# A change to a kernel

A Trainium2 kernel in Tile. Each change is traced through the code before it is run; then its result is given, and at the end why.

## The inputs

From the reference program:

~~~python
D_MODEL = 1024
BATCH = 1
SEQ = 512
DEPTH = 2
D_MIX = D_MODEL
FOX_HEADS = 8
FOX_HEAD_DIM = 64
FOX_WIDTH = FOX_HEADS * FOX_HEAD_DIM
Q_BLOCK = 128
S5_WIDTH = D_MIX - FOX_WIDTH
S5_GROUP = 16
S5_GROUPS = S5_WIDTH // S5_GROUP
S5_STATE = 64
EVEN_IN = 3 * FOX_WIDTH + FOX_HEADS + S5_WIDTH
MLSTM_HEADS = 8
MLSTM_HEAD_DIM = D_MIX // MLSTM_HEADS
MLSTM_CHUNK = 64
CONV_WIDTH = 4
ODD_IN = 4 * D_MIX + 2 * MLSTM_HEADS
N_GROUPS = 4
EXPERTS_PER_GROUP = 4
N_EXPERTS = N_GROUPS * EXPERTS_PER_GROUP
EXPERT_TOP_K = 2
D_EXPERT = 256
DN_ALPHA = (2 * DEPTH) ** 0.25
DN_BETA = (8 * DEPTH) ** -0.25
N_EVEN = (DEPTH + 1) // 2
N_ODD = DEPTH // 2
LN_EPS = 1e-5
kernel_name = 'fox_s5_mlstm_hmoe_deepnorm_trunk'
~~~

The reference program's inputs, by name, type and shape:

~~~text
x: float32 [1, 512, 1024]
ln_g: float32 [2, 2, 1024]
ln_b: float32 [2, 2, 1024]
even_w_in: float32 [1, 1024, 2056]
fox_f_bias: float32 [1, 8]
s5_a_re: float32 [1, 32, 64]
s5_a_im: float32 [1, 32, 64]
s5_log_dt: float32 [1, 32]
s5_b_re: float32 [1, 32, 64, 16]
s5_b_im: float32 [1, 32, 64, 16]
s5_c_re: float32 [1, 32, 16, 64]
s5_c_im: float32 [1, 32, 16, 64]
s5_d: float32 [1, 32, 16]
s5_w_glu: float32 [1, 512, 512]
s5_b_glu: float32 [1, 512]
even_w_out: float32 [1, 1024, 1024]
odd_w_in: float32 [1, 1024, 4112]
mlstm_conv_w: float32 [1, 4, 2048]
mlstm_conv_b: float32 [1, 2048]
mlstm_i_bias: float32 [1, 8]
mlstm_f_bias: float32 [1, 8]
odd_w_out: float32 [1, 1024, 1024]
moe_w_group: float32 [2, 1024, 4]
moe_b_group: float32 [2, 4]
moe_w_expert: float32 [2, 4, 1024, 4]
moe_b_expert: float32 [2, 4, 4]
moe_w_gate: float32 [2, 16, 1024, 256]
moe_w_up: float32 [2, 16, 1024, 256]
moe_w_down: float32 [2, 16, 256, 1024]
~~~

## The kernel

This version passes the check below. Parts that the changes do not touch are left out, as marked.

~~~python
from contextlib import ExitStack
import numpy as np
import concourse.bass as bass
import concourse.tile as tile
from concourse import mybir
from concourse.masks import make_identity
F32 = mybir.dt.float32
F32R = mybir.dt.float32r
BF16 = mybir.dt.bfloat16
I32 = mybir.dt.int32
AF = mybir.ActivationFunctionType
ALU = mybir.AluOpType
AX = mybir.AxisListType
PSUM = bass.MemoryType.PSUM
DRAM = bass.MemoryType.DRAM
ALPHA = 4.0 ** 0.25
EPS = 1e-5
MAGIC = 12582912.0
LOG2E = 1.4426950408889634
TWO_PI = 6.283185307179586
S5_AT = 1, 1, 2
QK_AT = 1, 3
NLAST = 2
def _f(x):
    return float(np.float32(x))
def _parts(value, bits):
    out = []
    rest = value
    for b in bits[:-1]:
        m = np.floor(np.log2(abs(rest)))
        q = 2.0 ** (b - 1 - m)
        p = np.round(rest * q) / q
        out.append(float(p))
        rest -= p
    out.append(_f(rest))
    return out
LN2_P = _parts(0.6931471805599453, (12, 24))
PI2_P = _parts(TWO_PI, (9, 9, 24))
class Trunk:
    def __init__(self, ctx, tc, I, out, dbg=None, stop=None):
        self.tc, self.nc, self.I, self.out = tc, tc.nc, I, out
        self.dbg = dbg or {}
        self.stop = stop
        self.piece_i = 0
# ... lines 45 to 47 left out
        def pool(name, bufs=1, **kw):
            return ctx.enter_context(tc.tile_pool(name=name, bufs=bufs, **kw))
        self.cp = pool("const")
        self.sp = pool("data")
        self.ps = pool("psum", space=PSUM)
        self.dr = pool("dram", space=DRAM)
        self.consts()
    BUFS = {"raw": 1, "raw2": 1, "wh": 2, "wl": 2, "x8": 4, "ca": 2, "s2": 9, "a": 9,
            "t": 5, "pt": 8, "xr": 4}
    def t(self, tag, shape, dtype=F32):
        self.n += 1
        return self.sp.tile(shape, dtype, tag=tag, bufs=self.BUFS[tag], name=f"{tag}_{self.n}")
    def sm(self, tag, shape, dtype=F32, bufs=2):
        self.n += 1
        return self.sp.tile(shape, dtype, tag=tag, bufs=bufs, name=f"{tag}_{self.n}")
    def p(self, tag, shape, dtype=F32):
        self.n += 1
        return self.ps.tile(shape, dtype, tag=tag, bufs=2,
                            name=f"{tag}_{self.n}")
    def D(self, name, ap):
        if name in self.dbg:
            self.nc.sync.dma_start(self.dbg[name], ap)
    def consts(self):
        nc, cp, I = self.nc, self.cp, self.I
        self.s5prm = cp.tile([128, 3, 32], F32, name="s5prm")
        nc.gpsimd.dma_start(self.s5prm, I["s5p"])
        self.ident = cp.tile([128, 128], F32, name="ident")
        make_identity(nc, self.ident)
        self.identb = cp.tile([128, 128], BF16, name="identb")
        nc.vector.tensor_copy(self.identb, self.ident)
        mf = self.t("t", [128, 128])
        nc.gpsimd.memset(mf, 0.0)
        nc.gpsimd.affine_select(mf, mf, pattern=[[-1, 128]], compare_op=ALU.is_ge,
                                fill=-1e30, base=0, channel_multiplier=1)
        self.maskqk = cp.tile([128, 128], BF16, name="maskqk")
        nc.vector.tensor_copy(self.maskqk, mf)
        mg = self.t("t", [128, 128])
        nc.gpsimd.memset(mg, 0.0)
        nc.gpsimd.affine_select(mg, mg, pattern=[[1, 128]], compare_op=ALU.is_ge,
                                fill=-1e30, base=0, channel_multiplier=-1)
        self.maskjt = cp.tile([128, 128], BF16, name="maskjt")
        nc.vector.tensor_copy(self.maskjt, mg)
# ... lines 90 to 93 left out
        self.tri = cp.tile([128, 128], BF16, name="tri")
        nc.vector.tensor_copy(self.tri, tr)
        self.onesb = cp.tile([128, 128], BF16, name="onesb")
# ... lines 97 to 103 left out
        self.sel = cp.tile([128, 2, 8], F32R, name="sel")
        nc.vector.tensor_copy(self.sel, sl)
        self.onesr = cp.tile([128, 1], F32R, name="onesr")
        nc.vector.tensor_copy(self.onesr, self.onesb[:, 0:1])
        self.ones = cp.tile([128, 1], F32, name="ones")
        nc.gpsimd.memset(self.ones, 1.0)
        self.nhalf = cp.tile([128, 1], F32, name="nhalf")
        nc.gpsimd.memset(self.nhalf, -0.5)
        self.sgn2 = cp.tile([128, 1], F32, name="sgn2")
        nc.gpsimd.memset(self.sgn2[0:64], 1.0)
        nc.gpsimd.memset(self.sgn2[64:128], -1.0)
        self.low = cp.tile([128, 5, 4, 4], BF16, name="low")
# ... lines 116 to 118 left out
        self.eoff = cp.tile([128, 16], F32, name="eoff")
        nc.gpsimd.iota(self.eoff, pattern=[[1, 16]], base=0, channel_multiplier=0,
                       allow_small_or_imprecise_dtypes=True)
        self.rover = cp.tile([128, 4], F32, name="rover")
        nc.gpsimd.iota(self.rover, pattern=[[128, 4]], base=2048, channel_multiplier=1,
                       allow_small_or_imprecise_dtypes=True)
        self.rgap = cp.tile([128, 4], F32, name="rgap")
        nc.vector.tensor_scalar(self.rgap, self.rover, -1.0, 2560.0, op0=ALU.mult, op1=ALU.add)
        self.iota1 = cp.tile([128, 128], F32, name="iota1")
        nc.gpsimd.iota(self.iota1, pattern=[[1, 128]], base=1, channel_multiplier=0,
                       allow_small_or_imprecise_dtypes=True)
        self.yd = self.dr.tile([2561, 1024], F32, name="yd")
        self.yo = [self.dr.tile([6145, 512], F32, name=f"yo{i}") for i in range(2)]
        self.cd = self.dr.tile([8192, 16], F32, name="cd")
        self.co = self.dr.tile([8192, 16], F32, name="co")
        self.xr = [None] * 4
    def router_consts(self):
        nc, cp = self.nc, self.cp
        rw = self.t("t", [128, 2, 8, 20])
        nc.gpsimd.dma_start(rw, self.I["rw"].rearrange("p l (k j) -> p l k j", k=8))
# ... lines 139 to 142 left out
        self.rw = cp.tile([128, 2, 8, 20], F32, name="rw")
        self.rs = cp.tile([128, 2, 20], F32, name="rs")
        self.rb = cp.tile([128, 2, 20], F32, name="rb")
# ... lines 146 to 152 left out
        ps = self.p("sm", [128, 2, 2, 20])
# ... lines 154 to 157 left out
    def zero_rows(self, i):
# ... lines 159 to 167 left out
        nc.sync.dma_start(own[:, 2 * i:2 * i + 2, :], z[:, None, :].to_broadcast([128, 2, 512]))
        last = self.yd[0:2048, :].rearrange("(p e) (h d) -> p (e h) d", p=128, h=2)[:, 32 - 2 * NLAST:, :]
        if i < NLAST:
            nc.sync.dma_start(last[:, 2 * i:2 * i + 2, :], z[:, None, :].to_broadcast([128, 2, 512]))
    def split(self, h, l, src, scale=None, eng=None):
        nc = self.nc
        if scale is None:
            a = nc.scalar.copy(h, src)
            b = (eng or nc.vector).tensor_sub(l, src, h.bitcast(F32))
            return a, b
        else:
            nc.scalar.activation(h, src, AF.Copy, scale=scale)
            nc.vector.scalar_tensor_tensor(l, src, scale, h.bitcast(F32),
                                           op0=ALU.mult, op1=ALU.subtract)
    def prefetch(self, shape, *a, **kw):
        self.ahead.append(self.load_piece(shape, *a, fresh=True, **kw))
    def load_piece(self, shape, htag="wh", ltag="wl", rtag="raw", eng=None, fresh=False, chunks=None, at=None, deps=None):
        nc = self.nc
        if self.ahead and not fresh:
            return self.ahead.pop(0)
        src = self.I["w"][self.piece_i if at is None else at]
        self.piece_i += at is None
        if rtag == "a":
            n = shape[1] // 2
            raws = [self.t("a", [128, 1024]) for _ in range(2)]
            for i, raw in enumerate(raws):
                nc.sync.dma_start(raw, src[:, i * 1024:(i + 1) * 1024])
            h = self.t(htag, shape, F32R)
            l = self.t(ltag, shape, F32R)
            for i, raw in enumerate(raws):
                cs = np.s_[:, i * n:(i + 1) * n, :]
                self.split(h[cs], l[cs], raw.rearrange("p (a b) -> p a b", a=n), eng=eng)
            return h, l
        raw = self.t(rtag, [128, 2048])
        h = self.t(htag, shape, F32R)
        l = self.t(ltag, shape, F32R)
        rv = raw.rearrange("p (a b) -> p a b", a=shape[1])
        if chunks is None:
            nc.sync.dma_start(raw, src)
            for ins, d in zip(self.split(h, l, rv, eng=eng), deps or ()):
                self.after(ins, [d])
        else:
            sv = src.rearrange("p (a b) -> p a b", a=shape[1])
            n = shape[1] // 4
            for c in range(4):
                cs = np.s_[:, c * n:(c + 1) * n, :]
                nc.sync.dma_start(rv[cs], sv[cs])
                chunks(c)
                self.split(h[cs], l[cs], rv[cs])
        return h, l
    def mm3(self, ps, a, b, first, last, ai, bi):
        nc = self.nc
        aH, aL = a
        bH, bL = b
        nc.tensor.matmul(ps, lhsT=aH[ai], rhs=bH[bi], start=first, stop=False)
        nc.tensor.matmul(ps, lhsT=aH[ai], rhs=bL[bi], start=False, stop=False)
        nc.tensor.matmul(ps, lhsT=aL[ai], rhs=bH[bi], start=False, stop=last)
    def load_ln(self, i):
        nc = self.nc
        g = self.t("a", [128, 1024])
        nc.sync.dma_start(g, self.I["ln"][2 * i:2 * i + 1, :].to_broadcast([128, 1024]))
        b = self.t("a", [128, 1024])
        nc.sync.dma_start(b, self.I["ln"][2 * i + 1:2 * i + 2, :].to_broadcast([128, 1024]))
        return g, b
    def rstd(self, ve):
        rs = self.sm("lnrs", [128, 1])
        self.last_pow = self.nc.gpsimd.tensor_tensor(rs, ve, self.nhalf, op=ALU.pow)
        return rs
    def ln_stats(self, y):
        V = self.nc.vector
        st = self.sm("lnst", [128, 2, 6])
        for i in range(2):
            V.bn_stats(st[:, i, :], y[:, i * 512:(i + 1) * 512])
        mv = self.sm("lnmv", [128, 2])
        V.bn_aggr(mv, st)
        ve = self.sm("lnve", [128, 1])
        V.tensor_scalar(ve, mv[:, 1:2], EPS, None, op0=ALU.add)
        return mv[:, 0:1], self.rstd(ve)
    def ln_apply(self, y, gb, mu, rs):
        V = self.nc.vector
        g, b = gb
        V.scalar_tensor_tensor(y, y, mu, g, op0=ALU.subtract, op1=ALU.mult)
        V.scalar_tensor_tensor(y, y, rs, b, op0=ALU.mult, op1=ALU.add)
    def ln_sums(self, y, s, gb):
        nc = self.nc
        V = nc.vector
        g, b = gb
        mu = self.sm("lnmu", [128, 1], bufs=4)
        V.tensor_scalar(mu, s[:, 0:1], s[:, 1:2], -1.0 / 1024, op0=ALU.add, op1=ALU.mult)
        yield
        q = self.sm("lns", [128, 1], bufs=4)
        junk = self.t("t", [128, 1024], BF16)
        self.last_act = nc.scalar.activation(junk, y, AF.Square, bias=mu, accum_out=q)
        V.scalar_tensor_tensor(y, y, mu, g, op0=ALU.add, op1=ALU.mult)
        ve = self.sm("lnve", [128, 1])
        V.tensor_scalar(ve, q, 1.0 / 1024, EPS, op0=ALU.mult, op1=ALU.add)
        rs = self.rstd(ve)
        yield
        self.last_ln = V.scalar_tensor_tensor(y, y, rs, b, op0=ALU.mult, op1=ALU.add)
        yield
    def proj_T(self, w, cols, x):
        ps = self.p("pj", [128, 512])
        for k in range(8):
            self.mm3(ps, w, (x[k // 4][0], x[k // 4][1]), k == 0, k == 7,
                     np.s_[:, k, cols], np.s_[:, k % 4, :])
        return ps
    def proj_tok(self, x, evac, eng=None):
        w = self.load_piece([128, 8, 256], eng=eng)
        for tp in range(2):
            ps = self.p("pj", [128, 2, 256])
            for i in range(2):
                tb = 2 * tp + i
                for k in range(8):
                    self.mm3(ps[:, i, :], x[k // 4], w, k == 0, k == 7,
                             np.s_[:, k % 4, tb * 128:(tb + 1) * 128], np.s_[:, k, :])
            evac(tp, ps)
            yield
    def gate_rows(self, w, x, m):
        ps = self.p("sm", [m, 512])
        for k in range(8):
            self.mm3(ps, w, x[k // 4], k == 0, k == 7, np.s_[:, k, :], np.s_[:, k % 4, :])
        return ps
    def small_w(self, name, m):
        nc = self.nc
        raw = self.t("t", [128, 8 * 40])
        nc.sync.dma_start(raw[:, :8 * m], self.I[name])
        h = self.t("pt", [128, 8, 40], F32R)
        l = self.t("pt", [128, 8, 40], F32R)
        self.split(h[:, :, :m], l[:, :, :m], raw[:, :8 * m].rearrange("p (a b) -> p a b", a=8))
        return h[:, :, :m], l[:, :, :m]
    def log_sigmoid(self, z):
        nc = self.nc
        ab = self.t("t", [8, 512])
        nc.vector.scalar_tensor_tensor(ab, z, -1.0, z, op0=ALU.mult, op1=ALU.min)
        e = self.t("t", [8, 512])
        nc.scalar.activation(e, ab, AF.Exp)
        ln = self.t("t", [8, 512])
        nc.scalar.activation(ln, e, AF.Ln, bias=1.0)
        nc.vector.scalar_tensor_tensor(z, z, 0.0, ln, op0=ALU.min, op1=ALU.subtract)
        return z
    def row_pair(self, src, name):
        nc = self.nc
        r = self.t("t", [128, 512], F32R)
        nc.gpsimd.memset(r.bitcast(F32), 0.0)
        nc.scalar.activation(r[0:8], src, AF.Copy, scale=-1.0)
        nc.vector.scalar_tensor_tensor(r[32:40], src, -1.0, r[0:8].bitcast(F32),
                                       op0=ALU.mult, op1=ALU.subtract)
        return r
    def mixer0(self):
        nc = self.nc
        x = [(self.t("x8", [128, 4, 512], F32R), self.t("x8", [128, 4, 512], F32R)) for _ in range(2)]
        raw = [self.t("ca", [128, 4, 512]) for _ in range(2)]
        def load_x(c):
            for i in (2 * c, 2 * c + 1):
                q, k = i // 4, i % 4
                nc.sync.dma_start(raw[q][:, k, :], self.I["xT"][q][:, k, :])
                sp = self.split(x[q][0][:, k, :], x[q][1][:, k, :], raw[q][:, k, :])
                if i == 0:
                    self.first_x = sp[1]
        ud = [self.dr.tile([8, 128, 64], F32, name=f"ud{b}") for b in range(4)]
# ... lines 328 to 354 left out
            def evac_v(tp, ps):
                vt = self.t("a", [128, 2, 2, 256], F32R)
                self.split(vt[:, 0], vt[:, 1], ps)
                vv.append(vt)
# ... lines 359 to 383 left out
    def fox_pair(self, pr, x, v, cneg):
# ... lines 385 to 391 left out
        for hh in range(2):
# ... lines 393 to 395 left out
            P = []
# ... lines 397 to 427 left out
    def s5_tmp(self, shape=(128, 32), dtype=F32):
        return self.sm("s5t", list(shape), dtype, bufs=11)
    def s5_exp(self, x, deps=()):
        nc, T = self.nc, self.s5_tmp
        xc = T()
# ... lines 433 to 456 left out
    def s5_params(self):
        nc, I, T, cp = self.nc, self.I, self.s5_tmp, self.cp
        V = nc.vector
        prm = self.s5prm
        are, aim, ldt = prm[:, 0, :], prm[:, 1, :], prm[:, 2, :]
        box, at = self.t("raw2", [128, 2048]), [0]
        def keep(n=None):
            m = 32 * (n or 1)
            at[0] += m
            v = box[:, at[0] - m:at[0]]
            return v if n is None else v.rearrange("p (a b) -> p a b", a=n)
# ... lines 468 to 470 left out
        V.tensor_tensor(ad, are, dt, op=ALU.mult)
        ph = T()
        V.tensor_tensor(ph, aim, dt, op=ALU.mult)
# ... lines 474 to 476 left out
        V.tensor_scalar(n, n, MAGIC, None, op0=ALU.subtract)
# ... lines 478 to 480 left out
        V.tensor_scalar(x, ph, 0.5, None, op0=ALU.mult)
        x2 = T()
        V.tensor_tensor(x2, x, x, op=ALU.mult)
# ... lines 484 to 486 left out
        def horner(coefs):
            q = T()
            V.tensor_scalar(q, x2, coefs[-1], None, op0=ALU.mult)
            for c in coefs[-2:0:-1]:
                V.scalar_tensor_tensor(q, q, c, x2, op0=ALU.add, op1=ALU.mult)
            return q
# ... lines 493 to 495 left out
        V.scalar_tensor_tensor(sh, sq, 1.0, x, op0=ALU.add, op1=ALU.mult)
        ch = T()
        V.tensor_scalar(ch, cq, 1.0, None, op0=ALU.add)
        co = T()
        V.tensor_tensor(co, sh, sh, op=ALU.mult)
        V.tensor_scalar(co, co, -2.0, 1.0, op0=ALU.mult, op1=ALU.add)
        si = T()
        V.scalar_tensor_tensor(si, sh, 2.0, ch, op0=ALU.mult, op1=ALU.mult)
        ss = T()
        V.tensor_scalar(ss, si, sgn2, -1.0, op0=ALU.mult, op1=ALU.mult)
        PR, PI = keep(9), keep(9)
# ... lines 507 to 511 left out
        V.tensor_tensor(lim, mag, si, op=ALU.mult)
# ... lines 513 to 515 left out
        V.tensor_tensor(den, are, are, op=ALU.mult)
        d2 = T()
        V.tensor_tensor(d2, aim, aim, op=ALU.mult)
        V.tensor_tensor(den, den, d2, op=ALU.add)
        V.reciprocal(den, den)
        ZR, ZI = keep(), keep()
        a1, a2 = T(), T()
        V.tensor_tensor(a1, num, are, op=ALU.mult)
        V.tensor_tensor(a2, lim, aim, op=ALU.mult)
        V.tensor_tensor(a1, a1, a2, op=ALU.add)
        V.tensor_tensor(ZR, a1, den, op=ALU.mult)
        V.tensor_tensor(a1, lim, are, op=ALU.mult)
        V.tensor_tensor(a2, num, aim, op=ALU.mult)
        V.tensor_tensor(a1, a1, a2, op=ALU.subtract)
        V.scalar_tensor_tensor(ZI, a1, sgn2, den, op0=ALU.mult, op1=ALU.mult)
# ... lines 531 to 547 left out
        V.tensor_tensor(R8, mag, mag, op=ALU.mult)
        V.tensor_tensor(R8, R8, R8, op=ALU.mult)
        V.tensor_tensor(R8, R8, R8, op=ALU.mult)
# ... lines 551 to 558 left out
        CS = []
        for i in range(2):
            C_, S_ = keep(9), keep(9)
# ... lines 562 to 574 left out
    def s5_batch(self, b, ud):
        nc, I, s5 = self.nc, self.I, self.s5
        V, G = nc.vector, nc.gpsimd
        E = V if b == 0 else G
# ... lines 579 to 594 left out
        def outer(out, tr, ti, m1, m2):
            sh = [128, 4, 8, 16]
            for h in range(2):
                g4 = slice(h * 4, h * 4 + 4)
                o = out[:, g4]
                t2 = self.t("pt", sh)
                E.tensor_tensor(o, tr[:, :, g4].rearrange("p s g -> p g s")[:, :, :, None].to_broadcast(sh),
                                m1[:, g4, None, :].to_broadcast(sh), op=ALU.mult)
                V.tensor_tensor(t2, ti[:, :, g4].rearrange("p s g -> p g s")[:, :, :, None].to_broadcast(sh),
                                m2[:, g4, None, :].to_broadcast(sh), op=ALU.mult)
                V.tensor_tensor(o, o, t2, op=ALU.add)
        def rows(x):
            return x.rearrange("p g s c -> p g (s c)")
# ... lines 608 to 610 left out
        WT = self.t("xr", [128, 8, 128])
# ... lines 612 to 616 left out
        CP = self.t("xr", [128, 8, 8, 16])
# ... lines 618 to 622 left out
        TT = self.t("xr", [128, 8, 128])
        last = G.memset(TT, 0.0)
        for q in range(2):
# ... lines 626 to 630 left out
            KT = self.t("pt", [16, 4, 128])
# ... lines 632 to 635 left out
        U = self.t("s2", [128, 8, 64])
        nc.sync.dma_start(U, ud.rearrange("s (c g) j -> (s c) g j", g=8))
        C = self.t("s2", [128, 8, 64])
        S = self.t("s2", [128, 8, 64])
# ... lines 640 to 646 left out
        self.after(G.tensor_tensor(v4(t1), lo(c0), hi(c1), op=ALU.mult), [last] if b == 0 else [])
# ... lines 648 to 659 left out
        V.tensor_tensor(t1, C, bp, op=ALU.mult)
        V.tensor_tensor(t2, S, sw, op=ALU.mult)
        V.tensor_tensor(t1, t1, t2, op=ALU.subtract)
# ... lines 663 to 667 left out
        XH = self.t("s2", [128, 8, 64])
        G.memset(XH[:, :, 0:1], 0.0)
        V.tensor_tensor(t1, C, t2, op=ALU.mult)
        V.tensor_tensor(sw, S, sw, op=ALU.mult)
# ... lines 672 to 678 left out
        yd = self.dr.tile([8, 128, 64], F32, name=f"yd5_{b}")
# ... lines 680 to 686 left out
        V.tensor_scalar(q, q, 0.044715, 1.0, op0=ALU.mult, op1=ALU.add)
        G.tensor_tensor(q, q, yt, op=ALU.mult)
        nc.scalar.activation(q, q, AF.Tanh, scale=0.7978845608028654)
        V.scalar_tensor_tensor(yt, q, 1.0, yt, op0=ALU.add, op1=ALU.mult)
# ... lines 691 to 698 left out
        self.after(nc.vector.tensor_scalar(bg, bg, 0.5, None, op0=ALU.mult), [dep])
# ... lines 700 to 718 left out
    def after(self, ins, deps):
        for d in deps:
            self.tc.add_manual_dep(ins.ins, d.ins.name, mybir.DependencyInfo(
                mybir.DependencyClass.NoSync, mybir.DependencyReason.DATA), reason="slot order")
    def out_proj(self, cat, xsrc, lnid, deps):
        nc = self.nc
        W = []
# ... lines 726 to 734 left out
        for tb in range(4):
# ... lines 736 to 753 left out
            for n in range(2):
                tp = self.p("tp", [128, 4, 128])
                for k in range(4):
                    nc.tensor.transpose(tp[:, k, :], y[:, (4 * n + k) * 128:(4 * n + k + 1) * 128], self.ident)
                yT = self.t("s2", [128, 4, 128])
                nc.scalar.copy(yT[:, 0:2], tp[:, 0:2])
# ... lines 760 to 766 left out
            self.route(tb, lnid // 2, gb, lT, mu, rs, first)
        self.D(f"x1_{lnid}", self.xr[0])
    def route(self, tb, layer, gb, lT, mu, rs, first):
        nc = self.nc
        V = nc.vector
        x = self.xr[tb]
        self.flush()
        lp = self.p("sm", [128, 20])
        nc.tensor.transpose(lp, lT, self.ident[0:20, 0:20])
        for _ in first:
            pass
        xs = (self.t("a", [128, 1024], F32R), self.t("a", [128, 1024], F32R))
        lg = self.sm("rlg", [128, 5, 4])
        lf = lg.rearrange("p a b -> p (a b)")
# ... lines 781 to 788 left out
        V.tensor_tensor(gt, lj, li, op=ALU.is_gt)
        V.tensor_tensor(eq, lj, li, op=ALU.is_equal)
        V.tensor_tensor(eq, eq, self.low, op=ALU.mult)
        V.tensor_tensor(gt, gt, eq, op=ALU.add)
        rk = self.sm("rrk", [128, 5, 4])
        V.tensor_reduce(rk, gt, axis=AX.X, op=ALU.add)
        mx = self.sm("rmx", [128, 5])
        V.tensor_reduce(mx, lg, axis=AX.X, op=ALU.max)
# ... lines 797 to 805 left out
        V.tensor_copy(selb, sel.rearrange("p a b -> p (a b)"))
        spl = self.split(xs[0], xs[1], x)
        if tb == 0:
            self.selbs, self.cm, self.xs, self.ses = [], [], [], []
            self.rows = self.sm("rrow", [128, 4, 2])
            self.pos = self.sm("rpos", [128, 4, 2], I32)
        self.selbs.append(selb)
        self.xs.append(xs)
        cnt = self.p("sm", [128, 16])
        for i in range(tb + 1):
            nc.tensor.matmul(cnt, lhsT=self.tri if i == tb else self.onesb, rhs=self.selbs[i],
                             start=i == 0, stop=i == tb)
        s16 = sel.rearrange("p a b -> p (a b)")
        cm = self.sm("rcm", [128, 16], bufs=8)
        cmi = V.scalar_tensor_tensor(cm, cnt, 1.0, s16, op0=ALU.add, op1=ALU.mult)
        self.routed = spl[0], cmi
        self.cm.append(cm)
        v = self.sm("rv", [128, 16])
        V.scalar_tensor_tensor(v, cnt, 16.0, self.eoff, op0=ALU.mult, op1=ALU.add)
        sv = self.sm("rsv", [128, 16])
        rows = self.rows[:, tb]
        ssum = self.sm("rss", [128, 1])
        V.scalar_tensor_tensor(sv, v, 1.0, s16, op0=ALU.mult, op1=ALU.mult, accum_out=ssum)
        V.tensor_reduce(rows[:, 0:1], sv, axis=AX.X, op=ALU.max)
        V.tensor_tensor(rows[:, 1:2], ssum, rows[:, 0:1], op=ALU.subtract)
        pos = self.pos[:, tb]
        V.tensor_copy(pos, rows)
        gs = self.sm("rgsum", [128, 1])
        V.tensor_reduce(gs, ex[:, 0, :], axis=AX.X, op=ALU.add)
        se = self.sm("rse", [128, 16], bufs=5)
        self.ses.append(se)
        es = self.sm("res", [128, 1])
        V.scalar_tensor_tensor(se, ex[:, 1:5, :].rearrange("p a b -> p (a b)"), 1.0, s16,
                               op0=ALU.mult, op1=ALU.mult, accum_out=es)
        V.tensor_tensor(es, es, gs, op=ALU.mult)
        V.reciprocal(es, es)
        V.tensor_scalar(se, se, es, None, op0=ALU.mult)
        def scatter(r, deps=False):
            ins = nc.gpsimd.indirect_dma_start(
                out=self.cd[:, :], out_offset=bass.IndirectOffsetOnAxis(ap=pos[:, r:r + 1], axis=0),
                in_=se, in_offset=None)
            if deps:
                self.after(ins, [self.last_pow])
        for r in range(2):
            if tb < 2 or tb == 2 and r == 0:
                scatter(r)
            else:
                self.later.append(lambda r=r: scatter(r, tb < 3))
        if tb == 3:
# ... lines 855 to 860 left out
    def flush(self):
        for f in self.later:
            f()
        self.later = []
    def sources(self):
        V = self.nc.vector
        T = lambda dt=F32: self.sm("rsr", [128, 4, 2], dt, bufs=4)
        rows, d, last, e = self.rows, T(), T(), T(I32)
        V.tensor_scalar(e, self.pos, 15, None, op0=ALU.bitwise_and)
        V.tensor_scalar(last, e, 15.5 - NLAST, None, op0=ALU.is_ge)
        V.scalar_tensor_tensor(last, rows, 2047.5, last, op0=ALU.is_lt, op1=ALU.mult)
        V.tensor_copy(d[:, :, 0], self.rover)
        V.scalar_tensor_tensor(d[:, :, 1], rows[:, :, 0], 2047.5, self.rgap, op0=ALU.is_ge, op1=ALU.mult)
        V.tensor_tensor(d[:, :, 1], d[:, :, 1], self.rover, op=ALU.add)
        V.tensor_tensor(d, d, rows, op=ALU.subtract)
        V.scalar_tensor_tensor(d, rows, 2047.5, d, op0=ALU.is_ge, op1=ALU.mult)
        V.tensor_tensor(rows, rows, d, op=ALU.add)
        V.tensor_scalar(d, rows, -1.0, 2560.0, op0=ALU.mult, op1=ALU.add)
        V.tensor_tensor(d, d, last, op=ALU.mult)
        V.tensor_tensor(rows, rows, d, op=ALU.add)
        self.src = self.sm("rsrc", [128, 4, 2], I32)
        V.tensor_copy(self.src, rows)
    MOE_TAGS = (("wh", "wl"), ("x8", "x8"))
    MOE_RAW = "raw", "ca", "ca"
    def moe_piece(self, base, i, j):
        return self.load_piece([128, 2, 1024] if i % 3 == 2 else [128, 4, 512], *self.MOE_TAGS[j % 2],
                               "raw2" if j == 3 else self.MOE_RAW[(j - (j > 3)) % 3], at=base + i,
                               eng=self.nc.gpsimd if i % 3 == 2 and i < 42 or i in (42, 45) else None,
                               deps=self.routed if j == 3 else None)
    def hidden(self, gu):
        nc = self.nc
        th = self.t("t", [128, 256])
        nc.scalar.activation(th, gu[:, 0:256], AF.Tanh, scale=0.5)
        nc.vector.scalar_tensor_tensor(th, th, 1.0, gu[:, 0:256], op0=ALU.add, op1=ALU.mult)
        nc.vector.scalar_tensor_tensor(th, th, 0.5, gu[:, 256:512], op0=ALU.mult, op1=ALU.mult)
        tp = self.p("sm", [128, 2, 128])
        for k in range(2):
            nc.tensor.transpose(tp[:, k, :], th[:, k * 128:(k + 1) * 128], self.ident)
        return tp
    def tok_T(self, x):
        for q in range(2):
            tp = self.p("tp", [128, 4, 128])
            for k in range(4):
                kk = q * 4 + k
                self.nc.tensor.transpose(tp[:, k, :], x[:, kk * 128:(kk + 1) * 128], self.ident)
            yield q, tp
    def dispatch(self, cms, ks, back=None):
# ... lines 908 to 910 left out
        for i in range(2):
            oh = self.t("t", [128, 2, n], F32R)
            for j in range(2):
                for m, c in enumerate(cms):
                    ins = nc.vector.tensor_scalar(oh[:, j, m * 128:(m + 1) * 128], self.iota1, c[2 * i + j], None,
                                                  op0=ALU.is_equal)
                    if len(self.banked) == 4:
                        self.after(ins, [self.banked[3][1]])
                ohs.append(oh[:, j, :])
        for m in range(n // 128 if back is not None else 0):
            tp = self.p("tp", [128, 512])
            for tb in range(4):
                nc.tensor.transpose(tp[:, tb * 128:(tb + 1) * 128], ohs[tb][:, m * 128:(m + 1) * 128].bitcast(F32),
                                    self.ident)
            o = self.t("pt", [128, 512], F32R)
            nc.scalar.copy(o, tp)
            back.append(o)
        for q in range(8 // ks):
            tp = self.p("tp", [128, ks, n])
            for k in range(ks):
                cs = slice((q * ks + k) * 128, (q * ks + k + 1) * 128)
                for tb in range(4):
                    for i in range(2):
                        nc.tensor.matmul(tp[:, k, :], lhsT=self.xs[tb][i][:, cs], rhs=ohs[tb],
                                         start=tb + i == 0, stop=tb + i == 4)
            yield q, tp
    def dispatch_first(self):
# ... lines 938 to 945 left out
        for q in range(4):
            tp = self.p(("pj", "mm")[q % 2], [128, 2, 256])
            self.banks.append(tp)
            for k in range(2):
                cs = slice((2 * q + k) * 128, (2 * q + k + 1) * 128)
                for tb in range(3):
                    for i in range(2):
                        nc.tensor.matmul(tp[:, k, :], lhsT=self.xs[tb][i][:, cs], rhs=ohs[tb],
                                         start=k + tb + i == 0, stop=False)
                yield
    def onehots(self, oh, tb):
        for m in range(2):
            self.nc.vector.tensor_scalar(oh[:, m * 128:(m + 1) * 128], self.iota1, self.cm[tb][:, m:m + 1], None,
                                         op0=ALU.is_equal)
    def dispatch_rest(self):
        for q, tp in enumerate(self.banks):
            for k in range(2):
                cs = slice((2 * q + k) * 128, (2 * q + k + 1) * 128)
                for i in range(2):
                    self.nc.tensor.matmul(tp[:, k, :], lhsT=self.xs[3][i][:, cs], rhs=self.oh3,
                                          start=False, stop=k + i == 2)
            yield q, tp
    def pair_parts(self, p, out, back=None):
        cms = [[c[:, e:e + 1] for c in self.cm] for e in (2 * p, 2 * p + 1)]
        for q, tp in self.dispatch(cms, 2, back) if p else self.dispatch_rest():
            if p % 2:
                hl = [self.t("s2", [128, 2, 256], F32R) for _ in range(2)]
            else:
                if q % 2 == 0:
                    full = [self.t("xr", [128, 4, 256], F32R) for _ in range(2)]
                hl = [f[:, (q % 2) * 2:(q % 2) * 2 + 2, :] for f in full]
            self.banked.append(self.split(hl[0], hl[1], tp))
# ... lines 978 to 980 left out
    def experts(self, layer):
# ... lines 982 to 993 left out
        nc.sync.dma_start(cb, self.cd[0:2048, :].rearrange("(p e) c -> p (e c)", e=16))
        back, last, gus, xs, used = [], [], {}, {0: x}, iter(range(48))
        prep = None
        def gate_up(e):
            es = slice((e % 2) * 128, (e % 2 + 1) * 128)
            gus[e] = gu = self.p("pj", [128, 512])
            for q in range(2):
                w = self.moe_piece(base, 3 * e + q, next(used))
                for k in range(4):
                    xk = xs[e // 2][q * 4 + k]
                    self.mm3(gu, xk, w, q == 0 and k == 0, q == 1 and k == 3, np.s_[:, es], np.s_[:, k, :])
        for e in range(16):
            if e % 2 == 0 and e < 14:
                xs[e // 2 + 1] = []
                prep = self.pair_parts(e // 2 + 1, xs[e // 2 + 1], back if e == 12 else None)
            if e < 15:
                gate_up(e)
# ... lines 1011 to 1018 left out
            c = cb[:, 17 * e:17 * e + 1]
            if e < 16 - NLAST:
                yo = self.t("a", [128, 1024])
            else:
                yo = (self.t("a", [128, 1024], F32R), self.t("a", [128, 1024], F32R))
                last.append(yo)
            for n in range(2):
                ns = np.s_[n * 512:(n + 1) * 512]
                ps = self.p("mm", [128, 512])
                for k in range(2):
                    self.mm3(ps, hT, w, k == 0, k == 1, np.s_[:, k, :], np.s_[:, k, ns])
                if e < 16 - NLAST:
                    nc.scalar.activation(yo[:, ns], ps, AF.Copy, scale=c)
                else:
                    self.split(yo[0][:, ns], yo[1][:, ns], ps, scale=c)
            if e < 16 - NLAST:
                nc.scalar.dma_start(yd[e], yo)
            if e == 15 - NLAST:
                self.gather()
                gb = self.load_ln(2 * layer + 1)
        self.piece_i += 48
        return back, last, gb
    def gather(self):
        nc = self.nc
        for tb in range(4):
            self.xr[tb] = self.t("xr", [128, 1024])
            nc.scalar.activation(self.xr[tb], self.xs[tb][0].bitcast(F32), AF.Copy, scale=ALPHA)
            nc.vector.scalar_tensor_tensor(self.xr[tb], self.xs[tb][1].bitcast(F32), ALPHA, self.xr[tb],
                                           op0=ALU.mult, op1=ALU.add)
        for r in range(2):
            for tb in range(4):
                nc.gpsimd.indirect_dma_start(
                    out=self.xr[tb], out_offset=None, in_=self.yd[:, :],
                    in_offset=bass.IndirectOffsetOnAxis(ap=self.src[:, tb, r:r + 1], axis=0),
                    compute_op=ALU.add)
    def overflow(self, layer, base):
        nc = self.nc
        yds = [y[1:6145, :].rearrange("(q p e) d -> q e p d", p=128, e=16) for y in self.yo]
        rv = nc.values_load(self.maxcnt[0:1, 0:1], min_val=0, max_val=1024)
        with self.tc.If(rv > 128):
            cs = self.dr.tile([128, 4, 16], F32, name=f"cs{layer}")
            for tb in range(4):
                nc.sync.dma_start(cs[:, tb, :], self.cm[tb])
            z = self.t("t", [128, 512])
            nc.gpsimd.memset(z, 0.0)
            for h in range(2):
                nc.sync.dma_start(self.co.rearrange("(h p a) b -> h p (a b)", h=2, p=128)[h], z)
            for tb in range(4):
                for r in range(2):
                    nc.gpsimd.indirect_dma_start(
                        out=self.co[:, :], in_=self.ses[tb], in_offset=None,
                        out_offset=bass.IndirectOffsetOnAxis(ap=self.pos[:, tb, r:r + 1], axis=0))
            cd = self.co.rearrange("(q p e) c -> q e p c", p=128, e=16)
            for r in range(1, 4):
                with self.tc.For_i(0, 16, 1) as e:
                    def chunk(q, k):
                        w = self.t("t", [128, 512])
                        nc.sync.dma_start(w, self.I["w"][bass.ds(e * 3 + (base + q), 1), :, k * 512:(k + 1) * 512]
                                          .rearrange("a p d -> (a p) d"))
                        return w
                    cc = self.sm("occ", [128, 4])
                    nc.sync.dma_start(cc, cs[:, :, bass.ds(e, 1)].rearrange("p a b -> p (a b)"))
                    cb = self.sm("ocb", [128, 1])
                    nc.sync.dma_start(cb, cd[r, bass.ds(e, 1), :, bass.ds(e, 1)].rearrange("a p c -> (a p) c"))
                    nc.vector.tensor_scalar(cc, cc, 128.0 * r, None, op0=ALU.subtract)
                    gu = self.p("sm", [128, 512])
                    for q, tp in self.dispatch([[cc[:, tb:tb + 1] for tb in range(4)]], 4):
                        xT = self.t("t", [128, 4, 128])
                        nc.vector.tensor_copy(xT, tp)
                        for k in range(4):
                            nc.tensor.matmul(gu, lhsT=xT[:, k, :], rhs=chunk(q, k),
                                             start=q == 0 and k == 0, stop=q == 1 and k == 3)
                    tp = self.hidden(gu)
                    hT = self.t("pt", [128, 2, 128])
                    nc.vector.tensor_copy(hT, tp)
                    for n in range(2):
                        ps = self.p("tp", [128, 512])
                        for k in range(2):
                            nc.tensor.matmul(ps, lhsT=hT[:, k, :], rhs=chunk(2, 2 * k + n), start=k == 0, stop=k == 1)
                        yo = self.t("t", [128, 512])
                        nc.vector.tensor_scalar(yo, ps, cb, None, op0=ALU.mult)
                        nc.sync.dma_start(yds[n][r - 1, bass.ds(e, 1)].rearrange("a p d -> (a p) d"), yo)
            src = self.sm("osrc", [128, 4, 2], I32, bufs=1)
            nc.vector.tensor_scalar(src, self.pos, 2047, 0, op0=ALU.subtract, op1=ALU.max)
            own = self.yd[2048:2560, :].rearrange("(a p) d -> a p d", p=128)
            for tb in range(4):
                for n in range(2):
                    ys = []
                    for r in range(2):
                        ys.append(self.t("t", [128, 512]))
                        nc.gpsimd.indirect_dma_start(
                            out=ys[r], out_offset=None, in_=self.yo[n][:, :],
                            in_offset=bass.IndirectOffsetOnAxis(ap=src[:, tb, r:r + 1], axis=0))
                    nc.vector.tensor_tensor(ys[0], ys[0], ys[1], op=ALU.add)
                    nc.sync.dma_start(own[tb][:, n * 512:(n + 1) * 512], ys[0])
    def moe(self, layer, done):
        nc = self.nc
        back, last, gb = self.experts(layer)
        ln = []
        for tb in range(6):
            if tb < 4:
                x = self.xr[tb]
                s = self.sm("lnsm", [128, 2], bufs=4)
                for n in range(2):
                    ns = np.s_[n * 512:(n + 1) * 512]
                    ps = self.p("pj" if n == 0 else "mm", [128, 512])
                    for i in range(NLAST):
                        for j in range(2):
                            nc.tensor.matmul(ps, lhsT=back[i][:, tb * 128:(tb + 1) * 128], rhs=last[i][j][:, ns],
                                             start=i + j == 0, stop=i == NLAST - 1 and j == 1)
                    nc.vector.scalar_tensor_tensor(x[:, ns], ps, 1.0, x[:, ns], op0=ALU.mult, op1=ALU.add,
                                                   accum_out=s[:, n:n + 1])
                ln.append(self.ln_sums(x, s, gb))
                next(ln[tb])
            if 0 < tb < 5:
                next(ln[tb - 1])
            if tb > 1:
                next(ln[tb - 2])
                if tb == 2 and layer == 0:
                    self.prefetch([128, 8, 256], deps=(self.last_act, self.last_ln))
                done(tb - 2, self.xr[tb - 2])
    def x_parts(self):
        self.x = [(self.t("x8", [128, 4, 512], F32R), self.t("x8", [128, 4, 512], F32R)) for _ in range(2)]
    def x_T(self, tb, x):
        if tb == 0:
            self.x_parts()
        for q, tp in self.tok_T(x):
            qs = np.s_[:, :, tb * 128:(tb + 1) * 128]
            self.split(self.x[q][0][qs], self.x[q][1][qs], tp)
    def mlstm_gates(self, x):
        nc = self.nc
        V = nc.vector
        w = self.small_w("ifw", 40)
        ps = self.gate_rows(w, x, 40)
# ... lines 1153 to 1163 left out
        V.tensor_tensor_scan(Gm, a, a, 0.0, op0=ALU.max, op1=ALU.max)
        self.ng = self.t("s2", [128, 512], F32R)
        nc.gpsimd.memset(self.ng.bitcast(F32), 0.0)
        for src, p in ((Gm, 0), (Fc, 64)):
            if p:
                V.tensor_tensor(Fc, Fc, Gm, op=ALU.add)
            nc.scalar.activation(self.ng[p:p + 8], src, AF.Copy, scale=-1.0)
            V.scalar_tensor_tensor(self.ng[p + 32:p + 40], src, -1.0, self.ng[p:p + 8].bitcast(F32),
                                   op0=ALU.mult, op1=ALU.subtract)
        yield
        tp = self.p("tp", [128, 4, 8])
        for tb in range(4):
            nc.tensor.transpose(tp[:, tb, :], a[:, tb * 128:(tb + 1) * 128], self.ident[0:8, 0:8])
        self.acol = self.sm("acol", [128, 4, 8], bufs=1)
        nc.scalar.copy(self.acol, tp)
    def conv_silu(self, ps, i):
        nc = self.nc
        V = nc.vector
        y = self.t("t", [128, 512])
        nc.scalar.activation(y, ps, AF.Identity, scale=self.cw[:, i, 3:4], bias=self.cb[:, i:i + 1])
        for d in (1, 2, 3):
            V.scalar_tensor_tensor(y[:, d:], ps[:, :512 - d], self.cw[:, i, 3 - d:4 - d], y[:, d:],
                                   op0=ALU.mult, op1=ALU.add)
        th = self.t("t", [128, 512])
        nc.scalar.activation(th, y, AF.Tanh, scale=0.5)
        V.scalar_tensor_tensor(y, th, 1.0, y, op0=ALU.add, op1=ALU.mult)
        o = self.t("a", [128, 2, 512], F32R)
        self.split(o[:, 0, :], o[:, 1, :], y)
        return o
    def mixer1(self):
# ... lines 1194 to 1202 left out
        def load_v(pr):
            vs[pr] = v = []
            def evac_v(tp, ps):
                vt = self.t("a", [128, 2, 2, 256], F32R)
                self.split(vt[:, 0], vt[:, 1], ps)
                v.append(vt)
            return self.proj_tok(x, evac_v, nc.gpsimd)
        def load_o(pr):
            w = self.load_piece([128, 8, 256], eng=nc.gpsimd, deps=(self.last_act, self.last_pow) if pr == 0 else None)
            ths[pr] = self.t("a", [128, 2, 512])
            for hh in range(2):
                nc.scalar.activation(ths[pr][:, hh, :], self.proj_T(w, np.s_[hh * 128:(hh + 1) * 128], x),
                                     AF.Tanh, scale=0.5)
                yield
        def load_qk(h):
            w = self.load_piece([128, 8, 256], eng=nc.gpsimd)
            qk[h] = []
            for i in range(2):
                qk[h].append(self.conv_silu(self.proj_T(w, np.s_[i * 128:(i + 1) * 128], x), 8 * i + h))
                yield
# ... lines 1223 to 1228 left out
        for h in range(8):
            W = []
# ... lines 1231 to 1251 left out
    def mlstm_scores(self, h, q, k, W):
        nc = self.nc
        V = nc.vector
        selh = self.sel[:, 0, h:h + 1].to_broadcast([128, 128])
        parts = [(self.t("pt", [128, 512], F32R), self.t("pt", [128, 512], F32R)) for _ in range(3)]
        for jb in range(4):
# ... lines 1258 to 1265 left out
            D = self.t("t", [128, 512])
# ... lines 1267 to 1274 left out
    def mlstm_out(self, h, W, v, th, dst):
        nc = self.nc
        V = nc.vector
# ... lines 1278 to 1293 left out
        V.tensor_tensor(r, r, den, op=ALU.max)
        V.reciprocal(r, r)
        V.scalar_tensor_tensor(r, th[:, h % 2, :], 1.0, r, op0=ALU.add, op1=ALU.mult)
        V.tensor_tensor(r, r, num, op=ALU.mult)
# ... lines 1298 to 1309 left out
        def store(tb, x):
            for n in range(2):
                ns = np.s_[n * 512:(n + 1) * 512]
                self.nc.sync.dma_start(self.out[tb * 128:(tb + 1) * 128, ns], x[:, ns])
        self.moe(1, store)
def make_body(tc, I, out, dbg=None, stop=None):
    with ExitStack() as ctx:
        T = Trunk(ctx, tc, I, out, dbg, stop)
        T.run()
def pack(inp):
    A = lambda n: np.asarray(inp[n])
    C = np.ascontiguousarray
    def kt(w, n):
        return w.reshape(n, 128, -1).transpose(1, 0, 2).reshape(128, 2048)
    P = []
    ew, ow = A("even_w_in")[0], A("odd_w_in")[0]
    def wout(w):
        for j in range(4):
            P.append(kt(w[j * 256:(j + 1) * 256], 2))
# ... lines 1329 to 1333 left out
    def moe(l):
        for e in range(16):
            gu = np.concatenate([A("moe_w_gate")[l, e], A("moe_w_up")[l, e]], axis=1)
            P.append(kt(gu[:512], 4))
            P.append(kt(gu[512:], 4))
            P.append(kt(A("moe_w_down")[l, e], 2))
# ... lines 1340 to 1348 left out
    def vo(base, pr):
        P.append(kt(ow[:, base + pr * 256:base + (pr + 1) * 256], 8))
    def qk(h):
        P.append(kt(np.concatenate([ow[:, h * 128:(h + 1) * 128], ow[:, 1024 + h * 128:1024 + (h + 1) * 128]], 1), 8))
# ... lines 1353 to 1361 left out
    def cols(w, n):
        return w.reshape(8, 128, n).transpose(1, 0, 2).reshape(128, 8 * n)
    x = A("x")[0]
    dup = lambda a: np.concatenate([a, a], 0)
    are, aim = A("s5_a_re")[0].T, A("s5_a_im")[0].T
# ... lines 1367 to 1392 left out
def kernel(**inputs):
    import concourse.bacc as bacc
    from concourse.bass_utils import run_bass_kernel_spmd
    nc = bacc.Bacc("TRN2", target_bir_lowering=False, num_devices=1)
    arrays = pack(inputs)
    I = {k: nc.dram_tensor("in_" + k, v.shape, F32, kind="ExternalInput").ap() for k, v in arrays.items()}
    out = nc.dram_tensor("out_0", (1, 512, 1024), F32, kind="ExternalOutput").ap()
    with tile.TileContext(nc) as tc:
        make_body(tc, I, out[0])
    r = run_bass_kernel_spmd(nc, [{"in_" + k: v for k, v in arrays.items()}], core_ids=[0])
    return r.results[0]["out_0"]
~~~

## The check

Each version is built for the chip and then run in the instruction-level simulator with its race detector on. The run must end, and the outputs must be finite and agree with the reference within bounds. A version can fail by a data race, a semaphore race, a deadlock, NaN or inf, wrong values, a read of memory that it has not written, or a refusal by the build. The simulator fills memory that was never written with NaN and refuses most reads of bytes that still belong to an earlier tile. Tile gives a tile its slot at its first write; tiles of one tag take their slots in the order in which the code first writes them, while other ready work may be reordered; a deadlock over slots is found when the kernel is built.

## Change 1, to the kernel above

~~~diff
--- before.py
+++ after.py
@@ -71,10 +71,13 @@
         nc, cp, I = self.nc, self.cp, self.I
         self.s5prm = cp.tile([128, 3, 32], F32, name="s5prm")
         nc.gpsimd.dma_start(self.s5prm, I["s5p"])
-        self.ident = cp.tile([128, 128], F32, name="ident")
-        make_identity(nc, self.ident)
+        self.identr = cp.tile([128, 128], F32R, name="ident")
+        self.ident = self.identr.bitcast(F32)
+        idf = self.t("t", [128, 128])
+        make_identity(nc, idf)
+        nc.vector.tensor_copy(self.identr, idf)
         self.identb = cp.tile([128, 128], BF16, name="identb")
-        nc.vector.tensor_copy(self.identb, self.ident)
+        nc.vector.tensor_copy(self.identb, idf)
         mf = self.t("t", [128, 128])
         nc.gpsimd.memset(mf, 0.0)
         nc.gpsimd.affine_select(mf, mf, pattern=[[-1, 128]], compare_op=ALU.is_ge,
@@ -205,7 +208,8 @@
         if chunks is None:
             nc.sync.dma_start(raw, src)
             for ins, d in zip(self.split(h, l, rv, eng=eng), deps or ()):
-                self.after(ins, [d])
+                if d is not None:
+                    self.after(ins, [d])
         else:
             sv = src.rearrange("p (a b) -> p a b", a=shape[1])
             n = shape[1] // 4
@@ -260,7 +264,7 @@
         self.last_act = nc.scalar.activation(junk, y, AF.Square, bias=mu, accum_out=q)
         V.scalar_tensor_tensor(y, y, mu, g, op0=ALU.add, op1=ALU.mult)
         ve = self.sm("lnve", [128, 1])
-        V.tensor_scalar(ve, q, 1.0 / 1024, EPS, op0=ALU.mult, op1=ALU.add)
+        V.tensor_scalar(ve, q, 1.0 / 1024, EPS / ALPHA ** 2, op0=ALU.mult, op1=ALU.add)
         rs = self.rstd(ve)
         yield
         self.last_ln = V.scalar_tensor_tensor(y, y, rs, b, op0=ALU.mult, op1=ALU.add)
@@ -819,6 +823,8 @@
         cm = self.sm("rcm", [128, 16], bufs=8)
         cmi = V.scalar_tensor_tensor(cm, cnt, 1.0, s16, op0=ALU.add, op1=ALU.mult)
         self.routed = spl[0], cmi
+        if tb == 3:
+            self.after(spl[1], [cmi])
         self.cm.append(cm)
         v = self.sm("rv", [128, 16])
         V.scalar_tensor_tensor(v, cnt, 16.0, self.eoff, op0=ALU.mult, op1=ALU.add)
@@ -839,7 +845,7 @@
                                op0=ALU.mult, op1=ALU.mult, accum_out=es)
         V.tensor_tensor(es, es, gs, op=ALU.mult)
         V.reciprocal(es, es)
-        V.tensor_scalar(se, se, es, None, op0=ALU.mult)
+        V.tensor_scalar(se, se, es, 1.0 / ALPHA, op0=ALU.mult, op1=ALU.mult)
         def scatter(r, deps=False):
             ins = nc.gpsimd.indirect_dma_start(
                 out=self.cd[:, :], out_offset=bass.IndirectOffsetOnAxis(ap=pos[:, r:r + 1], axis=0),
@@ -885,8 +891,8 @@
     def moe_piece(self, base, i, j):
         return self.load_piece([128, 2, 1024] if i % 3 == 2 else [128, 4, 512], *self.MOE_TAGS[j % 2],
                                "raw2" if j == 3 else self.MOE_RAW[(j - (j > 3)) % 3], at=base + i,
-                               eng=self.nc.gpsimd if i % 3 == 2 and i < 42 or i in (42, 45) else None,
-                               deps=self.routed if j == 3 else None)
+                               eng=self.nc.gpsimd if i % 3 == 2 and 2 < i < 42 or i in (42, 45) else None,
+                               deps=self.routed if j == 3 else (None, self.routed[1]) if j in (1, 2) else None)
     def hidden(self, gu):
         nc = self.nc
         th = self.t("t", [128, 256])
@@ -1039,18 +1045,14 @@
         self.piece_i += 48
         return back, last, gb
     def gather(self):
-        nc = self.nc
-        for tb in range(4):
-            self.xr[tb] = self.t("xr", [128, 1024])
-            nc.scalar.activation(self.xr[tb], self.xs[tb][0].bitcast(F32), AF.Copy, scale=ALPHA)
-            nc.vector.scalar_tensor_tensor(self.xr[tb], self.xs[tb][1].bitcast(F32), ALPHA, self.xr[tb],
-                                           op0=ALU.mult, op1=ALU.add)
         for r in range(2):
             for tb in range(4):
-                nc.gpsimd.indirect_dma_start(
+                if r == 0:
+                    self.xr[tb] = self.t("xr", [128, 1024])
+                self.nc.gpsimd.indirect_dma_start(
                     out=self.xr[tb], out_offset=None, in_=self.yd[:, :],
                     in_offset=bass.IndirectOffsetOnAxis(ap=self.src[:, tb, r:r + 1], axis=0),
-                    compute_op=ALU.add)
+                    **(dict(compute_op=ALU.add) if r else {}))
     def overflow(self, layer, base):
         nc = self.nc
         yds = [y[1:6145, :].rearrange("(q p e) d -> q e p d", p=128, e=16) for y in self.yo]
@@ -1121,11 +1123,13 @@
                 s = self.sm("lnsm", [128, 2], bufs=4)
                 for n in range(2):
                     ns = np.s_[n * 512:(n + 1) * 512]
-                    ps = self.p("pj" if n == 0 else "mm", [128, 512])
+                    ps = self.p(("pj" if n == 0 else "mm") if tb % 2 else "tp", [128, 512])
+                    for j in range(2):
+                        nc.tensor.matmul(ps, lhsT=self.identr, rhs=self.xs[tb][j][:, ns], start=j == 0, stop=False)
                     for i in range(NLAST):
                         for j in range(2):
                             nc.tensor.matmul(ps, lhsT=back[i][:, tb * 128:(tb + 1) * 128], rhs=last[i][j][:, ns],
-                                             start=i + j == 0, stop=i == NLAST - 1 and j == 1)
+                                             start=False, stop=i == NLAST - 1 and j == 1)
                     nc.vector.scalar_tensor_tensor(x[:, ns], ps, 1.0, x[:, ns], op0=ALU.mult, op1=ALU.add,
                                                    accum_out=s[:, n:n + 1])
                 ln.append(self.ln_sums(x, s, gb))
~~~

### Trace

1. The diff, in order.
   - `consts`: `identr`, an F32R const tile; `ident` becomes its F32 view; scratch `idf` in tag "t" (5 slots).
   - `load_piece`: entries of `deps` that are None are skipped.
   - `ln_sums`: the eps is divided by ALPHA squared.
   - `route`: at tb 3 an edge from `spl[1]` to `cmi`; `se` gets a factor 1/ALPHA.
   - `moe_piece`: i = 2 moves from Pool to Vector; j = 1, 2 get `(None, routed[1])`.
   - `gather`: the scaled copies of `self.xs` into `xr` go; the r = 0 gather becomes a plain write.
   - `moe`: two matmuls of `identr` with `self.xs[tb][j]` open each group; even tb uses tag "tp" for both n, odd tb uses "pj" and "mm".

2. Constants. `make_identity(nc, idf)` writes `idf`, and `tensor_copy(self.identr, idf)` writes every byte of `identr` before the first transpose can read `self.ident`. `idf` dies after the two copies, so tag "t" gets its slot back. 0 and 1 survive the rounding to F32R. As stationary operand, `identr` is F32R in SBUF beside F32R `xs`, the same pairing as the neighbouring `back` and `last`. No fault here.

3. Arithmetic. Is the scaling consistent? Before, y = ALPHA·x + m. Now y' = x + m/ALPHA = y/ALPHA, its variance is var/ALPHA², and `EPS / ALPHA ** 2` matches. The factor enters through `se`, which feeds `cd` by `scatter`, hence `cb` and each `c = cb[:, 17 * e:17 * e + 1]`, scaling both the stored `yo` and the `last` pairs. `overflow` scatters `self.ses`, the same `se`, into `co`, so that path carries it too. `x` arrives as high plus low halves times identity. The values agree.

4. The new edge at tb 3: can `spl[1]` waiting for `cmi` make a cycle? `cmi` needs `cnt`, which needs `self.selbs[i]` and the constants, and `s16`. None of these reads `xs`. `spl[1]` writes `xs[3][1]`, read only by later dispatch. The edge orders two Vector instructions and closes nothing. For j = 1, 2 the low half of a weight split waits for the same `cmi`; weights of those pieces are needed by gate_up only, after routing. No cycle among the printed lines.

5. `gather`. The r = 0 indirect DMA now overwrites `xr[tb]`, and the r = 1 DMA accumulates on the same tile. Does anything order the two? Tile tracks the write and the later read-modify-write of that tile, and supplies the semaphore wait. The Trainium skill warns that an accumulating DMA beside another access of the same bytes must wait for the earlier DMA's semaphore, and this tracked dependency gives that wait. Every row is gathered, so `xr` is wholly written.

6. What went with the removed block: `gather` held the printed final reads of `self.xs`. In the old order, at e = 13, those reads ended the lives of eight tiles of tag "a": `xs = (self.t("a", [128, 1024], F32R), self.t("a", [128, 1024], F32R))` for four tb. Now the last reads are in `moe`, after `experts` has returned. Does "a" with `"a": 9` still suffice?

7. Tag "a" by code order in the layer: eight `xs` tiles, then `yo` for e = 0 to 13 one at a time, then `g` and `b` of `load_ln` at e = 13, then `last` for e = 14 (h, l) and e = 15 (h, l).
   - e = 0: 8 + 1 = 9 slots, and `yo` turns over in the one spare as each store to `yd[e]` lands. This holds to e = 13.
   - After e = 13: `g` takes the ninth slot when `yo` of 13 is stored. `g` is read in `ln_sums`, so it lives into `moe`.
   - `b`, 14h, 14l, 15h and 15l need five more slots, all of them from `xs` tiles.
   All fourteen tiles have readers in `moe`, so only an early release of `xs` can feed the five.

8. Can the identity matmuls run early enough? They read only `identr` and `xs`, so other ready work may be reordered, and the choice of "tp" may serve that. Each psum tag has `bufs=2`.
   - tb 0: n = 0 and n = 1 both take "tp", whose dispatch users are finished after the pair made at e = 12. Four identity matmuls can run, and `xs[0][0]` and `xs[0][1]` are then free. Two slots: `b` and 14h.
   - tb 2: also "tp". Both slots are held by tb 0's open groups, which cannot be evacuated until the `last` matmuls have run. No release.
   - tb 1: n = 0 takes "pj", n = 1 takes "mm". Both halves of `xs[1]` are read by n = 0 and by n = 1, so neither tile goes free until the "mm" tile exists.
   - tb 3: its "mm" tile comes after tb 1's in tag order.

9. Is an "mm" slot available to tb 1? The tag's order is e14 n0, e14 n1, e15 n0, e15 n1, then `moe` tb 1. With two slots, the tile of tb 1 needs e15 n0 or e15 n1 to be released, thus evacuated by `self.split(yo[0][:, ns], yo[1][:, ns], ps, scale=c)` into 15h and 15l. Even e15 n0 needs e14 n0 or e14 n1 to be evacuated into 14h and 14l. But 14l is the fourth claim on three slots (the ninth, and two from `xs[0]`).

10. The ring: 14l waits for an `xs` tile to be released; the next is `xs[1]`, which waits for tb 1's "mm" tile; that waits for e15 n0 or n1 to leave; e15 n0 needs e14 n0 or n1 to leave; either of these leaves only once its low half is written to 14l. Could `b` be postponed? Tiles of one tag are first written in code order, and `b` precedes 14h. If the identity matmuls are not moved forward at all, `b` itself already lacks a slot, as tb 0's groups are followed by matmuls on `last`. So the most favourable order still closes the ring.

11. Unseen lines: parts of `experts` (982 to 993, 1011 to 1018), `route` and `dispatch` are left out. The printed `moe` reads `self.xs[tb][j]`, and the printed `route` allocates it from "a"; the old `gather` read the same list at e = 13. The verdict rests on those printed lines.

12. Weighing. Scaling, constants, gather order and the new edges close. The slot shortage in tag "a" needs no particular timing: at least four tiles are claimed where three slots can be free. Slots are assigned at build, so the scheduler should find nothing ready and report a deadlock before any simulation.

Verdict before the run: it deadlocks (chance of passing: 6 in 100).

### Result

The version deadlocked.

~~~text
DeadlockException: Deadlock detected!
Tile tp_1198_5822 (needed by I-5823, InstMatmult from kernel.py::1128) is waiting for a slot of tag 'tp' of pool 'psum' (bufs=2); all of that tag's slots are held by tp_1186_5776, tp_1187_5784.
Tile raw_1253_6119 (needed by I-6122, InstDMACopy from kernel.py::209) is waiting for a slot of tag 'raw' of pool 'data' (bufs=1); all of that tag's slots are held by raw_1205_5849.
Tile a_1171_5719 (needed by I-5728, InstTensorScalarPtr from kernel.py::183) is waiting for a slot of tag 'a' of pool 'data' (bufs=9); all of that tag's slots are held by a_1147_5623, a_1148_5625, a_1170_5718, a_613_2892, a_614_2893, a_645_3037, a_646_3038, a_683_3243, a_684_3244.
Tile mm_1183_5757 (needed by I-5758, InstMatmult from kernel.py::226) is waiting for a slot of tag 'mm' of pool 'psum' (bufs=2); all of that tag's slots are held by mm_1172_5720, mm_1173_5729.
If the tiles on a line above must be live at the same time, raise bufs= for their tag or give some of them another tag.
  line 1404, in kernel: with tile.TileContext(nc) as tc:
~~~

## Trying a fix

Steps 9 and 10 found this ring: `a_1171`, expert 14's low half, waits while six `xs` tiles keep slots; `mm_1183`, expert 15's first tile, waits behind `mm_1172` and `mm_1173`; `tp_1198`, tb 2's first, behind tb 0's `tp_1186` and `tp_1187`. The change's psum tags set it off.

~~~diff
--- before.py
+++ after.py
@@ -1124,5 +1124,5 @@
                 for n in range(2):
                     ns = np.s_[n * 512:(n + 1) * 512]
-                    ps = self.p(("pj" if n == 0 else "mm") if tb % 2 else "tp", [128, 512])
+                    ps = self.p(("tp", "pj", "sm", "mm")[tb], [128, 512])
                     for j in range(2):
                         nc.tensor.matmul(ps, lhsT=self.identr, rhs=self.xs[tb][j][:, ns], start=j == 0, stop=False)
~~~

The tiles `g`, `b`, 14h, 14l, 15h and 15l need six slots of "a". The spare slot and `xs[0]`, `xs[1]`, `xs[2]` offer seven, because their identity groups now hold "tp", "pj" and "sm", none of which waits for an "mm" tile. Only tb 3 follows expert 15 in "mm". No memory is added. The risk is a left-out holder of "sm", or a value fault that the deadlock hid; both seem unlikely. Chance of passing: 85 in 100.

The patched version passed the check.

The run confirms that the new tags break the ring and that the check's bounds hold; the patched version was not run on a chip. The patch cures the fault and keeps all of the change except its choice of PSUM tags. It gives up two free "sm" slots while tb 2's groups are open. "The change's psum tags set it off" is too strong: the `gather` hunk removed the early reads, and the tags only failed to release enough `xs` tiles in time. With the old tags even tb 0 would have needed an "mm" slot behind expert 15's tiles. Calling `load_ln` after expert 15 would not be enough alone: 14h, 14l, 15h and 15l would claim four slots, with only the spare and `xs[0]`'s two on offer, and tb 1's "mm" tile would still wait for 15l.

## Why change 1 failed

The deciding rule, from the section on the check: tiles of one tag are first written in code order, and a first write needs a free slot. Before the change, the printed `gather` read `self.xs` at e = 13 into `xr`, with no PSUM tile between, so their slots came back before `last` was written. The change left those tiles to readers that need PSUM slots of their own.

On a chip. The build stops while the instructions are being ordered, so no program exists and nothing reaches a chip.

The trace in hindsight. The verdict was right, and steps 6 to 10 decided it. The build refused the low half for e = 14, the very claim that step 9 counts as one too many.

The printed code contradicts one clause of step 4: `xs[3][1]` is not "read only by later dispatch", since the new identity matmuls in `moe` read it too. They come later, so the edge still closes no cycle. Also in step 4, "weights of those pieces are needed by gate_up only" is a guess: `gate_up(0)` takes j = 0 and 1, so j = 2 belongs to a later call, likely the down weights in the left-out lines of `experts`.

The patched version keeps those edges, the scaling of step 3 and the plain-write `gather` of step 5, and it passed with all of them in place, though no run tested one of them alone. The trace named no second fault, and none showed.

To carry over. When a change moves the last read of tiles from before to after later allocations of their tag, recount the live tiles of that tag at each later first write. Then follow whether each release waits on a slot of any tag, here one in PSUM, that needs one of those writes.
